# A change to a kernel

A Trainium2 kernel in Tile. Each change is traced through the code before it is run; then its result is given, and at the end why.

## The inputs

From the reference program:

~~~python
D_MODEL = 1024
BATCH = 1
SEQ = 512
DEPTH = 2
DEC_BATCH = 1
DEC_SEQ = 32
PAST_LEN = 256
CHUNK = 64
N_EVEN = (DEPTH + 1) // 2
N_ODD = DEPTH // 2
PLE_DIM = 256
RMS_EPS = 1e-6
A_WIDTH = 512
A_CONV = 3
B_WIDTH = 512
S5_GROUP = 16
S5_GROUPS = B_WIDTH // S5_GROUP
S5_STATE = 64
S5_BLOCK = 128
C_HEADS = 8
C_HEAD_DIM = 64
C_WIDTH = C_HEADS * C_HEAD_DIM
Q_BLOCK = 128
D_HEADS = 8
D_WIDTH = 512
D_HEAD_DIM = D_WIDTH // D_HEADS
GMLP_CHUNK = 128
D_FF = 2816
FFN_CONV = 3
EVEN_IN = 3 * A_WIDTH + B_WIDTH
ODD_IN = 3 * C_WIDTH + C_HEADS + 2 * D_WIDTH
MASK_VALUE = -1e30
kernel_name = "hybrid_streaming_encoder_step"
_first_inputs = setup_inputs
_narrow_inputs = setup_inputs
~~~

The reference program's inputs, by name, type and shape:

~~~text
x_prompt: float32 [1, 512, 1024]
x_sample: float32 [1, 32, 1024]
p_prompt: float32 [2, 1, 512, 256]
p_sample: float32 [2, 1, 32, 256]
cache_conv_a: float32 [1, 1, 2, 512]
state_ssm_re: float32 [1, 1, 32, 64]
state_ssm_im: float32 [1, 1, 32, 64]
cache_k: float32 [1, 1, 256, 8, 64]
cache_v: float32 [1, 1, 256, 8, 64]
cache_logf: float32 [1, 1, 256, 8]
cache_ffn_conv: float32 [2, 1, 2, 5632]
g_mix_pre: float32 [2, 1024]
g_mix_post: float32 [2, 1024]
g_ffn_pre: float32 [2, 1024]
g_ffn_post: float32 [2, 1024]
w_even_in: float32 [1, 1024, 2048]
w_conv_a: float32 [1, 3, 512]
s5_a_re: float32 [1, 32, 64]
s5_a_im: float32 [1, 32, 64]
s5_log_dt: float32 [1, 32]
s5_b_re: float32 [1, 32, 64, 16]
s5_b_im: float32 [1, 32, 64, 16]
s5_c_re: float32 [1, 32, 16, 64]
s5_c_im: float32 [1, 32, 16, 64]
s5_d: float32 [1, 32, 16]
w_glu: float32 [1, 512, 512]
w_even_out: float32 [1, 1024, 1024]
w_odd_in: float32 [1, 1024, 2568]
b_forget: float32 [1, 8]
w_spatial: float32 [1, 8, 128, 128]
b_spatial: float32 [1, 8, 128]
g_gmlp_v: float32 [1, 512]
w_odd_out: float32 [1, 1024, 1024]
w_ffn_up: float32 [2, 1024, 5632]
w_ffn_conv: float32 [2, 3, 5632]
w_ffn_down: float32 [2, 2816, 1024]
w_ple: float32 [2, 256, 1024]
w_ple_gate: float32 [2, 1024, 1024]
~~~

## The kernel

This version passes the check below. Parts that the changes do not touch are left out, as marked.

~~~python
from contextlib import ExitStack
import numpy as np
import concourse.bass as bass
import concourse.tile as tile
from concourse import mybir
from concourse._compat import with_exitstack
F32 = mybir.dt.float32
F32R = mybir.dt.float32r
I32 = mybir.dt.int32
AF = mybir.ActivationFunctionType
OP = mybir.AluOpType
PSUM = bass.MemoryType.PSUM
D = 1024
SEQ = 512
DEC = 32
T = SEQ + 2 + DEC
S0 = SEQ + 2
HALVES = ((0, 256), (256, T - 256))
NUP = 44
NG = 22
FF_PARTS = ((0, 8), (8, 16), (16, 22))
M = 137
# ... lines 23 to 27 left out
PC = {}
# ... lines 29 to 39 left out
def units():
    u = [("w_even_in", i, 8) for i in range(16)]
    u += [("w_glu", i, 8) for i in range(2)]
    u += [("w_even_out", i, 8) for i in range(8)]
    for layer in range(2):
        for p, (a, b) in enumerate(FF_PARTS):
            u += [("w_up%d" % layer, i, 8) for i in range(2 * a, 2 * b)]
            u += [("w_down%d_%d" % (layer, p), i, b - a) for i in range(8)]
        u += [("w_ple%d" % layer, i, 8) for i in range(2)]
# ... lines 49 to 55 stand in the diff
    nc = tc.nc
    vec, act, pool_e, pe = nc.vector, nc.scalar, nc.gpsimd, nc.tensor
    const = ctx.enter_context(tc.tile_pool(name="const", bufs=1))
    main = ctx.enter_context(tc.tile_pool(name="main", bufs=1))
    small = ctx.enter_context(tc.tile_pool(name="small", bufs=2))
# ... lines 61 to 79 stand in the diff
    ucur = [0]
    def take(n):
        i = ucur[0]
        ucur[0] += n
        return list(range(i, i + n))
    def mm_job(ps, u, ks, xh, xl, c0, n, k0=0):
        wh, wl = loaded[u]
        last = len(ks) - 1
        for i, k in enumerate(ks):
            h_ = xh[:, k, c0:c0 + n]
# ... lines 90 to 108 stand in the diff
            mm_job(ps, us[i], range(K), xh, xl, off, w)
            consume(half, i, ps[:, :w])
            if i == n - 1 and after[half] is not None:
                after[half]()
    prm = const.tile([128, NPRM], F32, tag="prm", name="prm")
    nc.sync.dma_start(prm, A["prm"])
    cst = const.tile([128, NCST], F32, tag="cst", name="cst")
    nc.gpsimd.dma_start(cst, A["cst"])
    ident = cst[:, 0:128]
    mask_p = cst[:, 128:256]
    mask_s = cst[:, 256:288]
# ... lines 120 to 133 stand in the diff
    def new_h():
        return main.tile([128, 8, T], F32, tag="h", name="h")
    def src_x(half):
        return Xh, Xl, HALVES[half][0]
    class Stat:
        def __init__(self, half):
            self.half, self.ss = half, None
        def add(self, src, scale=None):
# ... lines 142 to 165 stand in the diff
            rB = small.tile([128, T - 256], F32, tag="rB%d" % self.half, name="rB")
            act.activation(rB[:, :w], rp[:, :w], AF.Copy)
            return rB[:, :w]
    def split_x(k, c0, n, src, g=None):
        xh_, xl_ = Xh[:, k, c0:c0 + n], Xl[:, k, c0:c0 + n]
        act.activation(xh_, src, AF.Copy, scale=1.0 if g is None else g)
        if g is None:
            vec.tensor_tensor(xl_, src, xh_, op=OP.subtract)
        else:
            vec.scalar_tensor_tensor(xl_, src, g, xh_, op0=OP.mult, op1=OP.subtract)
    def residual(half, h, y, gpost, rB, gnext, want_stat):
# ... lines 177 to 183 stand in the diff
        if want_stat:
# ... lines 185 to 210 stand in the diff
        def conv_w(tap, ct):
            return P("conv_f", (layer * 3 + tap) * NUP + ct)
        st = [Stat(0), Stat(1)]
        for p, (f0, f1) in enumerate(FF_PARTS):
            gt = [[ff.tile([128, 8, w], F32R, tag="g%d%s" % (half, s), name="g%s" % s, bufs=1)
                   for s in "hl"] for half, (_, w) in enumerate(HALVES)]
            def c_up(half, i, ps, f0=f0, gt=gt):
                w = HALVES[half][1]
                f, kind = f0 + i // 2, i % 2
# ... lines 220 to 232 stand in the diff
                vec.scalar_tensor_tensor(t, U[:, 1:1 + w], conv_w(1, ct), t, op0=OP.mult, op1=OP.add)
                vec.scalar_tensor_tensor(t, U[:, 0:w], conv_w(0, ct), t, op0=OP.mult, op1=OP.add)
                if half == 1:
                    fo = fout[:, layer, ct].rearrange("p (a b) -> p a b", a=2)
                    pool_e.tensor_copy(fo[:, 0], U[:, 256:258])
                    pool_e.tensor_copy(fo[:, 1], U[:, w:w + 2])
                if kind == 0:
                    act.activation(t, t, AF.Gelu_apprx_tanh)
                    cg[half][f] = t
                else:
                    g = cg[half].pop(f)
                    vec.tensor_tensor(g, g, t, op=OP.mult)
# ... lines 245 to 254 stand in the diff
                    vec.tensor_tensor(yk, yk, ps, op=OP.add)
                if p == len(FF_PARTS) - 1:
# ... lines 257 to 267 stand in the diff
            nc.sync.dma_start(dbg["h_ffn%d" % layer], h)
        praw = ff.tile([128, 2, T], F32, tag="g0l", name="praw", bufs=1)
        nc.sync.dma_start(praw, A["p"][layer])
        phl = ff.tile([128, 2, 2, T], F32R, tag="g1l", name="phl", bufs=1)
        ph, pl = phl[:, 0], phl[:, 1]
        act.activation(ph, praw, AF.Copy)
        vec.tensor_tensor(pl, praw, ph, op=OP.subtract)
        us = take(2)
        prefetch(us[1])
        emb = []
        for half, (c0, w) in enumerate(HALVES):
# ... lines 279 to 284 left out
        st = [Stat(0), Stat(1)]
        def c_gate(half, j, ps):
            c0, w = HALVES[half]
            hk = h[:, j, c0:c0 + w]
# ... lines 289 to 292 left out
            vec.tensor_tensor(hk, hk, t, op=OP.add)
            if next_g is None:
                nc.sync.dma_start(A["o_y"][:, j, c0:c0 + w], hk)
            else:
                st[half].add(hk)
        res = [None, None]
        def a_gate(half):
            def f():
                if next_g is None:
                    return
# ... lines 303 to 320 stand in the diff
        rB = [None, None]
        rB2 = [None, None]
# ... lines 323 to 331 stand in the diff
        UUh = main.tile([128, 2, 16 * M], F32, tag="h", name="UUh")
        UU = UUh[:, 0].rearrange("p (f j m) -> p f j m", f=4, j=4)
        U4 = UUh[:, 1].rearrange("p (q m) -> p q m", q=16)
        pool_e.memset(UU[:, :, :, 128:129], 0.0)
        def c_u(half, f, ps):
            r = rB[half].rearrange("p (m j) -> p m j", j=2)
            if half == 0:
                vec.tensor_tensor(UU[:, f, :, 0:64].rearrange("p j m -> p m j"),
                                  ps.rearrange("p (m j) -> p m j", j=4),
                                  rB[0].rearrange("p (m j) -> p m j", j=4), op=OP.mult)
# ... lines 342 to 357 left out
        def ts(a, s1, op0, s2=None, op1=None, out=None):
# ... lines 359 to 390 left out
        p2 = float(np.float32(np.pi - p1).view(np.int32) & ~0xFFF)
        p2 = float(np.int32(p2).view(np.float32))
# ... lines 393 to 398 left out
        tt(q, q, OP.mult, out=q)
        sg = ts(q, -2.0, OP.mult, 1.0, OP.add, out=q)
        r2 = tt(ph, ph, OP.mult)
# ... lines 402 to 406 left out
        sv(sn, 1.0, ph, OP.add, OP.mult, out=sn)
        tt(sn, sg, OP.mult, out=sn)
        sv(cs, 1.0, sg, OP.add, OP.mult, out=cs)
        pw = s5.tile([128, 5, 2, 16], F32, tag="pw", name="pw")
        tt(mag, cs, OP.mult, out=pw[:, 1, 0])
        tt(mag, sn, OP.mult, out=pw[:, 1, 1])
# ... lines 413 to 426 left out
        e4 = (new(), new())
# ... lines 428 to 435 left out
        tt(den, d2, OP.add, out=den)
# ... lines 437 to 439 left out
        tt(fr, d2, OP.add, out=fr)
        tt(fr, den, OP.mult, out=fr)
        fi = tt(pw[:, 1, 1], ar, OP.mult)
# ... lines 443 to 470 stand in the diff
        seg = s5.tile([128, M], F32, tag="seg", name="seg")
# ... lines 472 to 486 stand in the diff
            t = pt([128, 2, 16, 16], "bt")
            vec.tensor_tensor(t[:, 0], raw[:, 0], bq(fr), op=OP.mult)
            vec.tensor_tensor(t[:, 1], raw[:, 1], bq(fi), op=OP.mult)
            vec.tensor_tensor(bb[:, 0], t[:, 0], t[:, 1], op=OP.subtract)
            vec.tensor_tensor(t[:, 0], raw[:, 1], bq(fr), op=OP.mult)
            vec.tensor_tensor(t[:, 1], raw[:, 0], bq(fi), op=OP.mult)
            vec.tensor_tensor(bb[:, 1], t[:, 0], t[:, 1], op=OP.add)
            act.activation(bb[:, 2], bb[:, 1], AF.Copy, scale=-1.0)
            act.activation(bb[:, 3], bb[:, 0], AF.Copy)
            act.activation(raw[:, 0], raw[:, 2], AF.Copy)
            act.activation(raw[:, 1], raw[:, 3], AF.Copy, scale=-1.0)
            act.activation(raw[:, 3], raw[:, 2], AF.Copy, scale=-1.0)
            act.activation(raw[:, 2], raw[:, 1], AF.Copy)
        def prep_c(tau):
            if tau == 0:
                for g in range(2):
# ... lines 503 to 519 stand in the diff
            for j in range(3):
                t = [s5.tile([128, 2, 4, 16], F32, tag="gt", name="gt", bufs=2) for _ in range(2)]
                for i in range(2):
                    p_ = pw[:, 3 - j, i, q0:q0 + 4][:, None, :, None].to_broadcast([128, 2, 4, 16])
                    vec.tensor_tensor(t[i], bb[:, 2 * i:2 * i + 2, q0:q0 + 4], p_, op=OP.mult)
                for g in range(2):
                    s = slice(g * 64, g * 64 + 64)
                    vec.tensor_tensor(G[s, :, :, j, g * 16:g * 16 + 16], t[0][s], t[1][s], op=OP.add)
# ... lines 528 to 585 left out
        def back(s):
            q0 = 2 * s
            sp = SP.pop(s)
            ps = aux.tile([128, 512], F32, tag="y", name="yp", bufs=1)
            for i in range(2):
                o = ps[:, i * M:i * M + M]
                for r in range(2):
                    pe.matmul(o, Cm[:, r, q0 + i, 1:5].rearrange("p t c -> p (t c)"), sp[:, r, i, 0:M],
                              start=(r == 0), stop=False)
# ... lines 595 to 601 stand in the diff
        for ch in range(4):
            prep_g(ch)
        def shuffle(back_):
            for blk in range(4):
                for j in range(4):
                    a = UU[blk * 32:blk * 32 + 32, :, j, :]
# ... lines 608 to 614 stand in the diff
        def c_a(half, i, ps):
            c0, w = HALVES[half]
            f, kind = i // 3, i % 3
            if kind == 0:
                gct[half] = small.tile([128, T - 256], F32, tag="gc%d" % half, name="gct", bufs=1)
                vec.tensor_tensor(gct[half][:, :w], ps, rB2[half], op=OP.mult)
            elif kind == 1:
                if half == 0:
                    XCs[f] = s5.tile([128, T + 2], F32, tag="XC", name="XC", bufs=2)
                XC = XCs[f]
                vec.tensor_tensor(XC[:, 2 + c0:2 + c0 + w], ps, gct[half][:, :w], op=OP.mult)
                if half == 0:
                    pool_e.memset(XC[:, 0:2], 0.0)
                else:
                    o, _ = PC["hist_a"]
                    pool_e.tensor_copy(XC[:, S0:S0 + 2], prm[:, o + f:o + 8:4])
                    pool_e.tensor_copy(co[:, f, 0:2], XC[:, SEQ:SEQ + 2])
                    pool_e.tensor_copy(co[:, f, 2:4], XC[:, T:T + 2])
            else:
# ... lines 634 to 640 stand in the diff
                                         op0=OP.mult, op1=OP.add)
                vec.scalar_tensor_tensor(t, XC[:, c0:c0 + w], P("conv_a", f), t,
                                         op0=OP.mult, op1=OP.add)
                vec.tensor_tensor(yv, yv, t, op=OP.mult)
        def a_a(half):
            def f():
                c0, w = HALVES[half]
                for k in range(4):
                    split_x(k, c0, w, ya[:, k, c0:c0 + w])
            return f
        def each(n):
            if n % 2 == 1 and 3 <= n < 19:
# ... lines 653 to 659 stand in the diff
        GG = [s5.tile([128, 4, 4 * M], F32R, tag="E", name="GG", bufs=2) for _ in range(2)]
        Uf = UUh[:, 0].rearrange("p (f x) -> p f x", f=4)
        for f in range(4):
            act.activation(GG[0][:, f], Uf[:, f], AF.Copy)
            vec.tensor_tensor(GG[1][:, f], Uf[:, f], GG[0][:, f], op=OP.subtract)
        z = zero.rearrange("p (a b) -> p a b", a=4)
        act.activation(Xh[:, 4:8, SEQ:S0], z, AF.Copy)
        act.activation(Xl[:, 4:8, SEQ:S0], z, AF.Copy)
        us = take(2)
        prefetch(us[1])
        for jh in range(2):
# ... lines 671 to 677 stand in the diff
                tv = t.rearrange("p (j m) -> p j m", j=2)
                for a, b, m0, m1 in ((0, SEQ, 0, 128), (S0, T, SS0, M)):
                    xh_ = Xh[:, 4 + o, a:b].rearrange("p (m j) -> p j m", j=4)[:, 2 * jh:2 * jh + 2]
                    xl_ = Xl[:, 4 + o, a:b].rearrange("p (m j) -> p j m", j=4)[:, 2 * jh:2 * jh + 2]
# ... lines 682 to 690 stand in the diff
            return aux.tile([128, 512], F32, tag="sc", name="sc", bufs=2)
        kT, qT, vT, VD, uT = [at.tile([128, 4, T], F32, tag=n, name=n) for n in ("kT", "qT", "vT", "VD", "uT")]
        VT = at.tile([128, 4, 512], F32, tag="VT", name="VT")
        VS = at.tile([32, 2, 512], F32, tag="VS", name="VS")
        kS = at.tile([128, 4, 288], F32, tag="kS", name="kS")
        vC = at.tile([128, 2, 512], F32, tag="vC", name="vC")
        ws = at.tile([128, 8, 128], F32, tag="ws", name="ws")
        bs = at.tile([128, 4, 128], F32, tag="bs", name="bs")
        F = at.tile([8, 2, SEQ], F32, tag="F", name="F")
# ... lines 700 to 710 left out
        pool_e.affine_select(ws, ws, pattern=[[0, 8], [1, 128]], compare_op=OP.is_ge, fill=0.0, base=0,
                             channel_multiplier=-1)
        lf = at.tile([8, T], F32, tag="lf", name="lf")
        st = [Stat(0), Stat(1)]
        def c_in(half, i, ps):
# ... lines 716 to 724 left out
            vec.scalar_tensor_tensor(o, ps, 0.125 if dst is qT else 1.0, rB[half], op0=OP.mult, op1=OP.mult)
            if dst is kT and half == 1:
                pool_e.tensor_copy(kS[:, j, 256:288], kT[:, j, S0:T])
            if i == 3 and half == 1:
                nc.sync.dma_start(A["o_k"], kT)
            if i == 12 and half == 1:
                nc.sync.dma_start(A["o_v"], vT)
                to_tokens(vT, VT, VS[:, 0])
# ... lines 733 to 739 stand in the diff
                    if half == 1:
                        nc.sync.dma_start(A["o_gv"], VD[:, :, S0:T])
        def to_tokens(src, dst, dst_s):
            for b in range(5):
                a, n = (b * 128, 128) if b < 4 else (S0, DEC)
                ps = sc()
                for i in range(4):
                    pe.transpose(ps[:n, i * 128:i * 128 + 128], src[:, i, a:a + n], ident)
                act.activation(dst[:, b] if b < 4 else dst_s, ps[:n], AF.Copy)
        def forget():
            x = lf[:, :]
            a, b = [at.tile([8, T], F32, tag="pT", name="ab", bufs=2) for _ in range(2)]
# ... lines 752 to 777 left out
        def softmax(S, n):
# ... lines 779 to 781 left out
            act.activation(S[:, :n], S[:, :n], AF.Exp, bias=mx[:, 1:2], accum_out=mx[:, 2:3])
            vec.reciprocal(mx[:, 3:4], mx[:, 2:3])
            dg = at.tile([128, 128], F32, tag="dg", name="dg", bufs=2)
            vec.tensor_scalar(dg, ident, mx[:, 3:4], None, op0=OP.mult)
            return dg
        Gb = {}
        av = {}
        def attend(i, b):
            n = (b + 1) * 128
# ... lines 791 to 801 stand in the diff
                vec.scalar_tensor_tensor(S[:, :n], Gb[h_][:, :n], fq[:, b, h_:h_ + 1], ps[:, :n],
                                         op0=OP.add, op1=OP.add)
                vec.tensor_tensor(S[:, b * 128:n], S[:, b * 128:n], mask_p, op=OP.add)
                dg = softmax(S, n)
                pp = aux.tile([128, 512], F32, tag="pp", name="pp", bufs=1)
                for k in range(b + 1):
# ... lines 808 to 820 stand in the diff
                ps = sc()
                pe.matmul(ps[:, 0:288], sel[:, g], Fs[:, 1], start=True, stop=True)
                G_ = at.tile([128, SEQ], F32, tag="Gb", name="Gb", bufs=3)
                act.activation(G_[:, 0:288], ps[:, 0:288], AF.Copy)
                ps = sc()
                for r in range(4):
                    i, hh = divmod(4 * g + r, 2)
                    s = slice(hh * 64, hh * 64 + 64)
                    pe.matmul(ps[32 * r:32 * r + 32, 0:288], qT[s, i, S0:T], kS[s, i], start=True, stop=True,
                              tile_position=(hh * 64, 32 * r))
                S = at.tile([128, SEQ], F32, tag="S", name="S", bufs=3)
# ... lines 832 to 835 left out
                pp = aux.tile([128, 512], F32, tag="pp", name="pp", bufs=1)
                for k, n in ((0, 128), (1, 128), (2, 32)):
                    pe.matmul(pp[:n, k * 128:k * 128 + 128], S[:, k * 128:k * 128 + n], dg, start=True, stop=True)
                pT = at.tile([128, SEQ], F32, tag="pT", name="pT", bufs=2)
                act.activation(pT[:, 0:256], pp[:, 0:256], AF.Copy)
                act.activation(pT[0:32, 256:384], pp[0:32, 256:384], AF.Copy)
                if g == 0:
                    av_ = aux.tile([128, 512], F32, tag="av", name="av", bufs=1)
                for r in range(4):
                    h_ = 4 * g + r
                    i, hh = divmod(h_, 2)
                    for k in range(3):
                        n = 128 if k < 2 else 32
                        v_ = vC[:, k] if k < 2 else VS[:, 0]
                        pe.matmul(av_[hh * 64:hh * 64 + 64, i * 32:i * 32 + 32], v_[:, h_ * 64:h_ * 64 + 64],
# ... lines 851 to 915 stand in the diff
    pad = np.zeros((2, D), np.float32)
    def feat(x):
        return np.ascontiguousarray(x.T.reshape(-1, 128, x.shape[0]).transpose(1, 0, 2))
    A["x"] = feat(np.concatenate([f["x_prompt"][0], pad, f["x_sample"][0]]))
    A["p"] = np.stack([feat(np.concatenate([f["p_prompt"][l, 0], pad[:, :256], f["p_sample"][l, 0]]))
                       for l in range(2)])
    def blocks(w, cols=None):
        K, N = w.shape
        b = w.reshape(K // 128, 128, N // 128, 128).transpose(2, 1, 0, 3)
        return np.ascontiguousarray(b if cols is None else b[cols])
    def quads(w):
        b = blocks(w)
        n, _, k, _ = b.shape
# ... lines 929 to 997 left out
def host_results(o):
# ... lines 999 to 1003 left out
    ff = o["o_ffn"].transpose(1, 3, 2, 0).reshape(2, 1, 4, 2 * NG * 128)
# ... lines 1005 to 1016 left out
    A = {n: nc.dram_tensor("in_" + n, a.shape, F32, kind="ExternalInput").ap() for n, a in H.items()}
    for n, shape in OUTS.items():
        A[n] = nc.dram_tensor("out_" + n, shape, F32, kind="ExternalOutput").ap()
# ... lines 1020 to 1024 left out
~~~

## The check

Each version is built for the chip and then run in the instruction-level simulator with its race detector on. The run must end, and the outputs must be finite and agree with the reference within bounds. A version can fail by a data race, a semaphore race, a deadlock, NaN or inf, wrong values, a read of memory that it has not written, or a refusal by the build. The simulator fills memory that was never written with NaN and refuses most reads of bytes that still belong to an earlier tile. Tile gives a tile its slot at its first write; tiles of one tag take their slots in the order in which the code first writes them, while other ready work may be reordered; a deadlock over slots is found when the kernel is built.

## Change 1, to the kernel above

~~~diff
--- before.py
+++ after.py
@@ -49,7 +49,7 @@
         u += [("w_gate%d" % layer, i, 8) for i in range(8)]
         if layer == 0:
             u += [("w_odd_in", i, 8) for i in range(21)]
-            u += [("w_odd_out", i, 8) for i in range(8)]
+            u += [("w_odd_out", i, 8) for _ in range(2) for i in range(8)]
     return u
 @with_exitstack
 def trunk_kernel(ctx: ExitStack, tc: tile.TileContext, A: dict, dbg=None):
@@ -61,19 +61,21 @@
     mm = ctx.enter_context(tc.tile_pool(name="mm", bufs=4, space=PSUM))
     ulist = units()
     loaded = []
-    wsc = {}
-    def wscope(stack, name, n, bufs, raws):
-        wsc["pool"] = stack.enter_context(tc.tile_pool(name=name, bufs=bufs))
-        wsc["raws"], wsc["end"] = raws, len(loaded) + n
-        wsc["ahead"] = 2 if bufs > 5 else 1
+    wmain = ctx.enter_context(tc.tile_pool(name="wmain", bufs=4))
+    wsc = {"extra": None, "n": 0, "end": 0}
+    def wscope(n, extra=None):
+        wsc["extra"], wsc["n"], wsc["end"] = extra, 0, wsc["end"] + n
     def prefetch(i):
-        wpool = wsc["pool"]
         while len(loaded) <= min(i, wsc["end"] - 1):
+            n, ex = wsc["n"], wsc["extra"]
+            wsc["n"] += 1
+            wp = ex if ex is not None and n // 4 % 2 else wmain
+            rp, rb = (ex, 1) if ex is not None and n % 3 == 2 else (wmain, 2)
             name, idx, K = ulist[len(loaded)]
-            raw = wpool.tile([128, 8, 128], F32, tag="raw", name="raw", bufs=wsc["raws"])
+            raw = rp.tile([128, 8, 128], F32, tag="raw", name="raw", bufs=rb)
             nc.sync.dma_start(raw[:, :K], A[name][idx])
-            wh = wpool.tile([128, 8, 128], F32R, tag="wh", name="wh")
-            wl = wpool.tile([128, 8, 128], F32R, tag="wl", name="wl")
+            wh = wp.tile([128, 8, 128], F32R, tag="wh", name="wh", bufs=4)
+            wl = wp.tile([128, 8, 128], F32R, tag="wl", name="wl", bufs=4)
             act.activation(wh[:, :K], raw[:, :K], AF.Copy)
             vec.tensor_tensor(wl[:, :K], raw[:, :K], wh[:, :K], op=OP.subtract)
             loaded.append((wh, wl))
@@ -90,19 +92,22 @@
             pe.matmul(ps[:, :n], wh[:, k0 + i, :], h_, start=(i == 0), stop=False)
             pe.matmul(ps[:, :n], wh[:, k0 + i, :], xl[:, k, c0:c0 + n], start=False, stop=False)
             pe.matmul(ps[:, :n], wl[:, k0 + i, :], h_, start=False, stop=(i == last))
-    def phase(n, K, src, consume, delta=4, after=(None, None), each=None):
+    def phase(n, K, src, consume, delta=4, after=(None, None), each=None, halves=(0, 1), ahead=2):
         us = take(n)
-        seq = []
-        for i in range(n + delta):
-            if i < n:
-                seq.append((0, i))
-            if i >= delta:
-                seq.append((1, i - delta))
+        if len(halves) == 1:
+            seq = [(halves[0], i) for i in range(n)]
+        else:
+            seq = []
+            for i in range(n + delta):
+                if i < n:
+                    seq.append((0, i))
+                if i >= delta:
+                    seq.append((1, i - delta))
         for m_, (half, i) in enumerate(seq):
             if each is not None:
                 each(m_)
-            if half == 0:
-                prefetch(us[i] + wsc["ahead"])
+            if half == halves[0]:
+                prefetch(us[i] + ahead)
             c0, w = HALVES[half]
             ps = mm.tile([128, 512], F32, tag="mm", name="ps")
             xh, xl, off = src(half)
@@ -120,14 +125,16 @@
     ones = const.tile([128, 1], F32, tag="ones", name="ones")
     vec.memset(ones, 1.0)
     mhalf = const.tile([128, 4], F32, tag="mhalf", name="mhalf")
-    vec.memset(mhalf, -0.5)
     zero = const.tile([128, 8], F32, tag="zero", name="zero")
     vec.memset(zero, 0.0)
+    act.activation(mhalf, zero[:, 0:4], AF.Gelu_apprx_tanh)
+    vec.memset(mhalf, -0.5)
     def P(name, j=0, n=1):
         o, _ = PC[name]
         return prm[:, o + j:o + j + n]
-    hcs = const.tile([128, 2, NUP, 4], F32, tag="hcs", name="hcs")
-    nc.gpsimd.dma_start(hcs[:, :, :, 2:4], A["cache_ffn"])
+    hca = const.tile([128, NUP, 2], F32, tag="hca", name="hca")
+    hcs = const.tile([128, 2, NUP, 2], F32, tag="hcs", name="hcs")
+    nc.gpsimd.dma_start(hcs, A["cache_ffn"])
     fout = const.tile([128, 2, NUP, 4], F32, tag="fout", name="fout")
     Xh = main.tile([128, 8, T], F32R, tag="xh", name="Xh")
     Xl = main.tile([128, 8, T], F32R, tag="xl", name="Xl")
@@ -142,24 +149,24 @@
             w = HALVES[self.half][1]
             first = self.ss is None
             t = small.tile([128, T - 256], F32, tag="ss%d" % self.half if first else "sq", name="sq",
-                           bufs=1 if first else 2)
+                           bufs=1 if first else 3)
             act.activation(t[:, :w], src, AF.Square)
             if first:
                 self.ss = t
             else:
                 vec.tensor_tensor(self.ss[:, :w], self.ss[:, :w], t[:, :w], op=OP.add)
-        def fin(self, nfeat, aux, tag):
+        def fin(self, nfeat, alloc):
             w = HALVES[self.half][1]
             starts = (0, 128) if self.half == 0 else (0, 128, w - 128)
             nb = len(starts)
-            pc = aux.tile([128, 512], F32, tag=tag, name="pc")
+            pc = alloc()
             for b, s in enumerate(starts):
                 pe.matmul(pc[:, b:b + 1], self.ss[:, s:s + 128], ones, start=True, stop=True)
             mc = small.tile([128, 4], F32, tag="mc", name="mc")
             vec.tensor_scalar(mc[:, :nb], pc[:, :nb], 1.0 / nfeat, EPS, op0=OP.mult, op1=OP.add)
             rc = small.tile([128, 4], F32, tag="rc", name="rc")
             pool_e.tensor_tensor(rc[:, :nb], mc[:, :nb], mhalf[:, :nb], op=OP.pow)
-            rp = aux.tile([128, 512], F32, tag=tag, name="rp")
+            rp = alloc()
             for b, s in enumerate(starts):
                 pe.matmul(rp[:, s:s + 128], rc[:, b:b + 1].to_broadcast([128, 128]), ident,
                           start=True, stop=True)
@@ -177,7 +184,7 @@
         c0, w = HALVES[half]
         st = Stat(half)
         for k in range(8):
-            yk, hk = y[:, k, c0:c0 + w], h[:, k, c0:c0 + w]
+            yk, hk = y[:, k], h[:, k, c0:c0 + w]
             vec.scalar_tensor_tensor(yk, yk, P(gpost[0], gpost[1] * 8 + k), rB, op0=OP.mult, op1=OP.mult)
             vec.tensor_tensor(hk, hk, yk, op=OP.add)
             split_x(k, c0, w, hk, None if gnext is None else P(gnext[0], gnext[1] * 8 + k))
@@ -185,26 +192,35 @@
             for k in range(8):
                 st.add(h[:, k, c0:c0 + w])
         return st
-    def tail(layer, h, out_name, next_g):
-        fs = ExitStack()
-        wscope(fs, "wf%d" % layer, 18 + NUP + 24, 7, 3)
-        ff = fs.enter_context(tc.tile_pool(name="ff%d" % layer, bufs=2))
-        aux = fs.enter_context(tc.tile_pool(name="fa%d" % layer, bufs=2, space=PSUM))
-        y = ff.tile([128, 8, T], F32, tag="y", name="y", bufs=1)
-        rB = [None, None]
+    def out_proj(layer, h, y, alloc, rB, halves, each=None):
         st = [Stat(0), Stat(1)]
         def c_out(half, j, ps):
-            c0, w = HALVES[half]
-            yk = y[:, j, c0:c0 + w]
-            act.activation(yk, ps, AF.Copy)
-            st[half].add(ps)
+            act.activation(y[half][:, j], ps, AF.Copy)
+            st[half].add(y[half][:, j])
         def a_out(half):
             def f():
-                r = st[half].fin(D, aux, "st")
-                s2 = residual(half, h, y, ("g_mix_post", layer), r, ("g_ffn_pre", layer), True)
-                rB[half] = s2.fin(D, aux, "st")
+                r = st[half].fin(D, alloc)
+                s2 = residual(half, h, y[half], ("g_mix_post", layer), r, ("g_ffn_pre", layer), True)
+                rB[half] = s2.fin(D, alloc)
             return f
-        phase(8, 8, src_x, c_out, after=(a_out(0), a_out(1)))
+        phase(8, 8, src_x, c_out, delta=6, after=(a_out(0), a_out(1)), halves=halves, each=each)
+    def tail(layer, h, rB, halves, next_g):
+        fs = ExitStack()
+        ff = fs.enter_context(tc.tile_pool(name="ff%d" % layer, bufs=2))
+        wscope(8 + 2 * NG + 24 + 10, fs.enter_context(tc.tile_pool(name="wf%d" % layer, bufs=4)))
+        aux = fs.enter_context(tc.tile_pool(name="fa%d" % layer, bufs=2, space=PSUM))
+        def alloc():
+            return aux.tile([128, 512], F32, tag="st", name="st")
+        prefetch(ucur[0] + 2)
+        if h is None:
+            h = new_h()
+            for c0, w in HALVES:
+                nc.sync.dma_start(h[:, :, c0:c0 + w], A["x"][:, :, c0:c0 + w])
+        def new_y():
+            return [ff.tile([128, 8, w], F32, tag="y%d" % i, name="y", bufs=1)
+                    for i, (_, w) in enumerate(HALVES)]
+        out_proj(layer, h, new_y(), alloc, rB, halves)
+        y = new_y()
         if dbg is not None and "h_mix%d" % layer in dbg:
             nc.sync.dma_start(dbg["h_mix%d" % layer], h)
         cg = [{}, {}]
@@ -220,13 +236,13 @@
                 ct = f + NG * kind
                 U = ff.tile([128, T - 254], F32, tag="U", name="U", bufs=3)
                 vec.tensor_tensor(U[:, 2:2 + w], ps, rB[half], op=OP.mult)
-                hist = hcs[:, layer, ct]
+                hist = hca[:, ct]
                 if half == 0:
                     pool_e.memset(U[:, 0:2], 0.0)
-                    pool_e.tensor_copy(hist[:, 0:2], U[:, 256:258])
+                    pool_e.tensor_copy(hist, U[:, 256:258])
                 else:
-                    pool_e.tensor_copy(U[:, 0:2], hist[:, 0:2])
-                    pool_e.tensor_copy(U[:, 258:260], hist[:, 2:4])
+                    pool_e.tensor_copy(U[:, 0:2], hist)
+                    pool_e.tensor_copy(U[:, 258:260], hcs[:, layer, ct])
                 t = ff.tile([128, T - 256], F32, tag="ct%d" % kind, name="t", bufs=2)
                 t = t[:, :w]
                 act.activation(t, U[:, 2:2 + w], AF.Copy, scale=conv_w(2, ct))
@@ -245,10 +261,9 @@
                     gh, gl = gt[half]
                     act.activation(gh[:, f - f0], g, AF.Copy)
                     vec.tensor_tensor(gl[:, f - f0], g, gh[:, f - f0], op=OP.subtract)
-            phase(2 * (f1 - f0), 8, src_x, c_up)
+            phase(2 * (f1 - f0), 8, src_x, c_up, delta=6)
             def c_down(half, j, ps, p=p):
-                c0, w = HALVES[half]
-                yk = y[:, j, c0:c0 + w]
+                yk = y[half][:, j]
                 if p == 0:
                     act.activation(yk, ps, AF.Copy)
                 else:
@@ -257,11 +272,11 @@
                     st[half].add(yk)
             def a_down(half):
                 def f():
-                    r = st[half].fin(D, aux, "st")
-                    residual(half, h, y, ("g_ffn_post", layer), r, None, False)
+                    r = st[half].fin(D, alloc)
+                    residual(half, h, y[half], ("g_ffn_post", layer), r, None, False)
                 return f
             last = p == len(FF_PARTS) - 1
-            phase(8, f1 - f0, lambda half, gt=gt: (gt[half][0], gt[half][1], 0), c_down,
+            phase(8, f1 - f0, lambda half, gt=gt: (gt[half][0], gt[half][1], 0), c_down, delta=6,
                   after=(a_down(0), a_down(1)) if last else (None, None))
         nc.sync.dma_start(A["o_ffn"][:, layer], fout[:, layer])
         if dbg is not None and "h_ffn%d" % layer in dbg:
@@ -303,18 +318,24 @@
                 c0, w = HALVES[half]
                 for k in range(8):
                     split_x(k, c0, w, h[:, k, c0:c0 + w], P(next_g[0], next_g[1] * 8 + k))
-                res[half] = st[half].fin(D, aux, "st")
+                res[half] = st[half].fin(D, alloc)
             return f
-        phase(8, 8, src_x, c_gate, after=(a_gate(0), a_gate(1)))
+        phase(8, 8, src_x, c_gate, delta=6, after=(a_gate(0), a_gate(1)))
         if dbg is not None and "h_out%d" % layer in dbg:
             nc.sync.dma_start(dbg["h_out%d" % layer], h)
         fs.close()
-        return res
+        return h, res
     def mixer_even(h):
         ms = ExitStack()
-        wscope(ms, "wm0", 18, 4, 2)
         s5 = ms.enter_context(tc.tile_pool(name="s5", bufs=1))
         aux = ms.enter_context(tc.tile_pool(name="s5p", bufs=1, space=PSUM))
+        def alloc():
+            return aux.tile([128, 512], F32, tag="st", name="st")
+        Ec = s5.tile([128, 16, M], F32, tag="E", name="Ec", bufs=2)
+        Es = s5.tile([128, 16, M], F32, tag="E", name="Es", bufs=2)
+        Bm = s5.tile([128, 2, 16, 128], F32, tag="Bm", name="Bm")
+        Cm = s5.tile([128, 2, 16, 5, 32], F32, tag="Cm", name="Cm")
+        Tm = s5.tile([128, 16, 128], F32, tag="Tm", name="Tm")
         def pt(shape, name):
             return s5.tile(shape, F32, tag="pt", name=name, bufs=4)
         st = [Stat(0), Stat(1)]
@@ -323,9 +344,10 @@
         for half, (c0, w) in enumerate(HALVES):
             for k in range(8):
                 split_x(k, c0, w, h[:, k, c0:c0 + w], P("g_mix_pre", k))
+        for half, (c0, w) in enumerate(HALVES):
             for k in range(8):
                 st[half].add(h[:, k, c0:c0 + w])
-            rB[half] = st[half].fin(D, aux, "st")
+            rB[half] = st[half].fin(D, alloc)
             t = s5.tile([128, T - 256], F32, tag="rs%d" % half, name="rB2")
             act.activation(t[:, :w], rB[half], AF.Square)
             rB2[half] = t[:, :w]
@@ -443,28 +465,30 @@
         tt(zr, ai, OP.mult, out=d2)
         tt(fi, d2, OP.subtract, out=fi)
         tt(fi, den, OP.mult, out=fi)
-        Ec = s5.tile([128, 16, M], F32, tag="E", name="Ec", bufs=2)
-        Es = s5.tile([128, 16, M], F32, tag="E", name="Es", bufs=2)
-        pool_e.tensor_copy(Ec[:, :, 0], e4[0])
-        pool_e.tensor_copy(Es[:, :, 0], e4[1])
+        pool_e.memset(Cm, 0.0)
+        pool_e.memset(Tm, 0.0)
+        ya = s5.tile([128, 4, T], F32, tag="ya", name="ya")
+        et = ya.rearrange("p f t -> p (f t)")[:, 0:2048].rearrange("p (a q m) -> p a q m", a=2, q=16)
+        vec.tensor_copy(Ec[:, :, 0], e4[0])
+        vec.tensor_copy(Es[:, :, 0], e4[1])
         for b in range(7):
             k = 1 << b
-            t = [pt([128, 16, 64], "et") for _ in range(2)]
-            a0, a1 = t[0][:, :, :k], t[1][:, :, :k]
-            n0, n1 = t[0][:, :, 0], t[1][:, :, 0]
+            en = vec if b < 6 else pool_e
+            a0, a1 = et[:, 0, :, :k], et[:, 1, :, :k]
+            n0, n1 = et[:, 0, :, 0], et[:, 1, :, 0]
             x0, x1 = Ec[:, :, k - 1], Es[:, :, k - 1]
-            pool_e.tensor_tensor(n0, x0, x0, op=OP.mult)
-            pool_e.tensor_tensor(n1, x1, x1, op=OP.mult)
-            pool_e.tensor_tensor(n0, n0, n1, op=OP.add)
-            pool_e.tensor_scalar(n0, n0, -0.5, 1.5, op0=OP.mult, op1=OP.add)
-            pool_e.tensor_tensor(x0, x0, n0, op=OP.mult)
-            pool_e.tensor_tensor(x1, x1, n0, op=OP.mult)
+            vec.tensor_tensor(n0, x0, x0, op=OP.mult)
+            vec.tensor_tensor(n1, x1, x1, op=OP.mult)
+            vec.tensor_tensor(n0, n0, n1, op=OP.add)
+            vec.tensor_scalar(n0, n0, -0.5, 1.5, op0=OP.mult, op1=OP.add)
+            vec.tensor_tensor(x0, x0, n0, op=OP.mult)
+            vec.tensor_tensor(x1, x1, n0, op=OP.mult)
             fc = Ec[:, :, k - 1:k].to_broadcast([128, 16, k])
             fs_ = Es[:, :, k - 1:k].to_broadcast([128, 16, k])
             for o, x, y, op in ((Ec, Ec, Es, OP.subtract), (Es, Es, Ec, OP.add)):
-                pool_e.tensor_tensor(a0, x[:, :, 0:k], fc, op=OP.mult)
-                pool_e.tensor_tensor(a1, y[:, :, 0:k], fs_, op=OP.mult)
-                pool_e.tensor_tensor(o[:, :, k:2 * k], a0, a1, op=op)
+                en.tensor_tensor(a0, x[:, :, 0:k], fc, op=OP.mult)
+                en.tensor_tensor(a1, y[:, :, 0:k], fs_, op=OP.mult)
+                en.tensor_tensor(o[:, :, k:2 * k], a0, a1, op=op)
         for o, v in ((Ec, 1.0), (Es, 0.0)):
             pool_e.memset(o[:, :, 128:129], v)
             pool_e.tensor_copy(o[:, :, SS0:M], o[:, :, 0:8])
@@ -472,15 +496,10 @@
         vec.memset(seg, 1.0)
         vec.memset(seg[:, 0:1], 0.0)
         vec.memset(seg[:, 128:129], 0.0)
-        Bm = s5.tile([128, 2, 16, 128], F32, tag="Bm", name="Bm")
-        Cm = s5.tile([128, 2, 16, 5, 32], F32, tag="Cm", name="Cm")
-        Tm = s5.tile([128, 16, 128], F32, tag="Tm", name="Tm")
         bc = UUh[:, 1]
         raw = bc[:, 0:1024].rearrange("p (a q c) -> p a q c", a=4, q=16)
         bb = bc[:, 1024:2048].rearrange("p (a q c) -> p a q c", a=4, q=16)
         nc.gpsimd.dma_start(raw, A["s5_bc"])
-        pool_e.memset(Cm, 0.0)
-        pool_e.memset(Tm, 0.0)
         def bq(v, *shape):
             return v[:, :, None].to_broadcast([128, 16, 16])
         def prep_b():
@@ -503,17 +522,18 @@
                     act.activation(Cm[g * 64:g * 64 + 64, :, :, 0, g * 16:g * 16 + 16],
                                    raw[g * 64:g * 64 + 64, 0:2], AF.Copy)
                 return
-            t = [pt([128, 2, 16, 16], "ct") for _ in range(2)]
+            t = [s5.tile([128, 2, 16, 16], F32, tag="XC", name="ct", bufs=2) for _ in range(2)]
             for i in range(2):
                 p_ = pw[:, tau, i][:, None, :, None].to_broadcast([128, 2, 16, 16])
-                vec.tensor_tensor(t[i], raw[:, 2 * i:2 * i + 2], p_, op=OP.mult)
+                pool_e.tensor_tensor(t[i], raw[:, 2 * i:2 * i + 2], p_, op=OP.mult)
             for g in range(2):
                 s = slice(g * 64, g * 64 + 64)
-                vec.tensor_tensor(Cm[s, :, :, tau, g * 16:g * 16 + 16], t[0][s], t[1][s], op=OP.add)
+                pool_e.tensor_tensor(Cm[s, :, :, tau, g * 16:g * 16 + 16], t[0][s], t[1][s], op=OP.add)
         def prep_g(ch):
             q0 = 4 * ch
             G = pt([128, 2, 4, 4, 32], "G")
-            pool_e.memset(G, 0.0)
+            act.activation(G.rearrange("p a b c d -> p (a b c d)"),
+                           zero[:, 0:1].to_broadcast([128, 1024]), AF.Copy)
             for g in range(2):
                 s = slice(g * 64, g * 64 + 64)
                 act.activation(G[s, :, :, 3, g * 16:g * 16 + 16], bb[s, 0:2, q0:q0 + 4], AF.Copy)
@@ -595,7 +615,7 @@
                 pe.matmul(o, Tm[:, q0 + i], U4[:, q0 + i], start=False, stop=True)
             act.activation(U4[:, q0:q0 + 2].rearrange("p q m -> p (q m)"), ps[:, 0:2 * M],
                            AF.Gelu_apprx_tanh)
-        phase(4, 8, src_x, c_u, delta=2)
+        phase(4, 8, src_x, c_u, delta=2, ahead=1)
         prep_b()
         for tau in range(5):
             prep_c(tau)
@@ -608,7 +628,6 @@
                     b = U4[j * 32:j * 32 + 32].rearrange("p (f b) m -> p f b m", b=4)[:, :, blk, :]
                     nc.sync.dma_start(a if back_ else b, b if back_ else a)
         shuffle(False)
-        ya = s5.tile([128, 4, T], F32, tag="ya", name="ya")
         XCs = {}
         co = s5.tile([128, 4, 4], F32, tag="co", name="co")
         gct = [None, None]
@@ -634,7 +653,7 @@
                 XC = XCs[f]
                 yv = ya[:, f, c0:c0 + w]
                 vec.tensor_tensor(yv, ps, rB[half], op=OP.mult)
-                t = small.tile([128, T - 256], F32, tag="sq", name="t", bufs=2)
+                t = small.tile([128, T - 256], F32, tag="sq", name="t", bufs=3)
                 t = t[:, :w]
                 act.activation(t, XC[:, 2 + c0:2 + c0 + w], AF.Copy, scale=P("conv_a", 8 + f))
                 vec.scalar_tensor_tensor(t, XC[:, 1 + c0:1 + c0 + w], P("conv_a", 4 + f), t,
@@ -653,7 +672,7 @@
                 front((n - 3) // 2)
             if n % 2 == 1 and 7 <= n < 23:
                 back((n - 7) // 2)
-        phase(12, 8, src_x, c_a, delta=2, after=(a_a(0), a_a(1)), each=each)
+        phase(12, 8, src_x, c_a, delta=2, after=(a_a(0), a_a(1)), each=each, ahead=1)
         nc.sync.dma_start(A["o_conva"], co)
         nc.sync.dma_start(A["o_ssm"], so)
         shuffle(True)
@@ -671,7 +690,7 @@
             for o in range(4):
                 ps = mm.tile([128, 512], F32, tag="mm", name="ps")
                 mm_job(ps, us[o // 2], range(4), GG[0], GG[1], jh * 2 * M, 2 * M, k0=4 * (o % 2))
-                t = small.tile([128, 2 * M], F32, tag="sq", name="t", bufs=2)
+                t = small.tile([128, 2 * M], F32, tag="sq", name="t", bufs=3)
                 act.activation(t, ps[:, 0:2 * M], AF.Tanh, scale=0.5)
                 vec.scalar_tensor_tensor(t, t, 1.0, Uf[:, o, jh * 2 * M:(jh + 1) * 2 * M],
                                          op0=OP.add, op1=OP.mult)
@@ -682,9 +701,9 @@
                     act.activation(xh_, tv[:, :, m0:m1], AF.Copy, scale=0.5)
                     vec.scalar_tensor_tensor(xl_, tv[:, :, m0:m1], 0.5, xh_, op0=OP.mult, op1=OP.subtract)
         ms.close()
-    def mixer_odd(rB):
+    def mixer_odd(h, rB):
         ms = ExitStack()
-        wscope(ms, "wm1", 21, 4, 2)
+        wscope(29)
         at = ms.enter_context(tc.tile_pool(name="at", bufs=1))
         aux = ms.enter_context(tc.tile_pool(name="atp", bufs=1, space=PSUM))
         def sc():
@@ -733,7 +752,7 @@
             if dst is VD:
                 st[half].add(o)
                 if j == 3:
-                    r = st[half].fin(512, aux, "av")
+                    r = st[half].fin(512, sc)
                     for k in range(4):
                         o = VD[:, k, c0:c0 + w]
                         vec.scalar_tensor_tensor(o, o, P("g_gmlp", k), r, op0=OP.mult, op1=OP.mult)
@@ -791,11 +810,13 @@
             for hh in range(2):
                 h_ = 2 * i + hh
                 s = slice(hh * 64, hh * 64 + 64)
-                if b == 0:
+                if b % 2 == 0:
+                    m = n + 128
                     ps = sc()
-                    pe.matmul(ps, ident[0:8, h_:h_ + 1].to_broadcast([8, 128]), F[:, 1], start=True, stop=True)
+                    pe.matmul(ps[:, :m], ident[0:8, h_:h_ + 1].to_broadcast([8, 128]), F[:, 1, :m],
+                              start=True, stop=True)
                     Gb[h_] = at.tile([128, SEQ], F32, tag="Gb", name="Gb", bufs=3)
-                    act.activation(Gb[h_], ps, AF.Copy)
+                    act.activation(Gb[h_][:, :m], ps[:, :m], AF.Copy)
                 ps = sc()
                 pe.matmul(ps[:, :n], qT[s, i, b * 128:n], kT[s, i, 0:n], start=True, stop=True)
                 S = at.tile([128, SEQ], F32, tag="S", name="S", bufs=3)
@@ -808,13 +829,15 @@
                     pe.matmul(pp[:, k * 128:k * 128 + 128], S[:, k * 128:k * 128 + 128], dg, start=True, stop=True)
                 pT = at.tile([128, SEQ], F32, tag="pT", name="pT", bufs=2)
                 act.activation(pT[:, :n], pp[:, :n], AF.Copy)
-                if b == 0 and hh == 0:
+                hb = b // 2
+                if b % 2 == 0 and hh == 0:
                     av[i] = aux.tile([128, 512], F32, tag="av", name="av", bufs=1)
+                o = (b % 2) * 128
                 for k in range(b + 1):
-                    pe.matmul(av[i][s, b * 128:n], VT[:, k, h_ * 64:h_ * 64 + 64], pT[:, k * 128:k * 128 + 128],
+                    pe.matmul(av[i][s, o:o + 128], VT[:, k, h_ * 64:h_ * 64 + 64], pT[:, k * 128:k * 128 + 128],
                               start=(k == 0), stop=(k == b), tile_position=(0, hh * 64))
-            if b == 3:
-                act.activation(qT[:, i, 0:SEQ], av.pop(i), AF.Copy)
+            if b % 2 == 1:
+                act.activation(qT[:, i, hb * 256:hb * 256 + 256], av.pop(i)[:, 0:256], AF.Copy)
         def attend_s():
             av_ = None
             for g in range(2):
@@ -851,65 +874,75 @@
                                   pT[:n, k * 128 + 32 * r:k * 128 + 32 * r + 32],
                                   start=(k == 0), stop=(k == 2), tile_position=(0, hh * 64))
             act.activation(qT[:, :, S0:T], av_[:, 0:128].rearrange("p (i q) -> p i q", i=4), AF.Copy)
-        def gmlp():
-            VN = at.tile([128, 4, 512], F32, tag="vT", name="VN")
-            to_tokens(VD, VN, VS[:, 1])
-            for i in range(4):
-                ps = sc()
-                p2 = aux.tile([128, 512], F32, tag="pp", name="pp", bufs=1)
-                for hh in range(2):
-                    h_ = 2 * i + hh
-                    s = slice(hh * 64, hh * 64 + 64)
-                    d = slice(h_ * 64, h_ * 64 + 64)
-                    for c in range(4):
-                        pe.matmul(ps[s, c * 128:c * 128 + 128], VN[:, c, d], ws[:, h_], start=True, stop=True,
-                                  tile_position=(0, hh * 64))
-                    pe.matmul(p2[s, 0:32], VS[:, 1, d], ws[0:32, h_, 0:32], start=True, stop=True,
+        def gmlp(i, half):
+            ps = sc()
+            for hh in range(2):
+                h_ = 2 * i + hh
+                s = slice(hh * 64, hh * 64 + 64)
+                d = slice(h_ * 64, h_ * 64 + 64)
+                for c in range(2):
+                    pe.matmul(ps[s, c * 128:c * 128 + 128], VN[:, 2 * half + c, d], ws[:, h_],
+                              start=True, stop=True, tile_position=(0, hh * 64))
+                if half == 1:
+                    pe.matmul(ps[s, 256:288], VS[:, 1, d], ws[0:32, h_, 0:32], start=True, stop=True,
                               tile_position=(0, hh * 64))
-                t = at.tile([128, SEQ], F32, tag="S", name="t", bufs=3)
-                vec.tensor_tensor(t.rearrange("p (c t) -> p c t", c=4), ps.rearrange("p (c t) -> p c t", c=4),
-                                  bs[:, i][:, None, :].to_broadcast([128, 4, 128]), op=OP.add)
-                vec.tensor_tensor(uT[:, i, 0:SEQ], uT[:, i, 0:SEQ], t, op=OP.mult)
-                t = at.tile([128, SEQ], F32, tag="S", name="t", bufs=3)
-                vec.tensor_tensor(t[:, 0:32], p2[:, 0:32], bs[:, i, 0:32], op=OP.add)
-                vec.tensor_tensor(uT[:, i, S0:T], uT[:, i, S0:T], t[:, 0:32], op=OP.mult)
-        todo = [(attend, (i, b)) for i in range(4) for b in range(4)] + [(attend_s, ())]
+            t = at.tile([128, SEQ], F32, tag="S", name="t", bufs=3)
+            vec.tensor_tensor(t[:, 0:256].rearrange("p (c t) -> p c t", c=2),
+                              ps[:, 0:256].rearrange("p (c t) -> p c t", c=2),
+                              bs[:, i][:, None, :].to_broadcast([128, 2, 128]), op=OP.add)
+            u_ = uT[:, i, half * 256:half * 256 + 256]
+            vec.tensor_tensor(u_, u_, t[:, 0:256], op=OP.mult)
+            if half == 1:
+                vec.tensor_tensor(t[:, 256:288], ps[:, 256:288], bs[:, i, 0:32], op=OP.add)
+                vec.tensor_tensor(uT[:, i, S0:T], uT[:, i, S0:T], t[:, 256:288], op=OP.mult)
+        def split(half, k):
+            c0, w = HALVES[half]
+            src = qT if k < 4 else uT
+            split_x(k, c0, w, src[:, k % 4, c0:c0 + w])
+        todo = [(attend, (i, b)) for i in range(4) for b in range(2)]
         def each(n):
             if n >= 28 and todo:
                 f, a = todo.pop(0)
                 f(*a)
-        phase(21, 8, src_x, c_in, delta=2, each=each)
-        while todo:
-            f, a = todo.pop(0)
+        phase(21, 8, src_x, c_in, delta=2, each=each, ahead=1)
+        for f, a in todo:
             f(*a)
-        gmlp()
-        for half, (c0, w) in enumerate(HALVES):
-            for k in range(4):
-                split_x(k, c0, w, qT[:, k, c0:c0 + w])
-            for k in range(4):
-                split_x(4 + k, c0, w, uT[:, k, c0:c0 + w])
+        VN = at.tile([128, 4, 512], F32, tag="vT", name="VN")
+        to_tokens(VD, VN, VS[:, 1])
+        for i in range(4):
+            gmlp(i, 0)
+        for k in range(8):
+            split(0, k)
+        todo = [(attend, (i, b)) for i in range(4) for b in (2, 3)] + [(attend_s, ())]
+        todo += [(gmlp, (i, 1)) for i in range(4)]
+        def each2(n):
+            for _ in range(2):
+                if todo:
+                    f, a = todo.pop(0)
+                    f(*a)
+        r2 = [None, None]
+        yA = at.tile([128, 8, 256], F32, tag="VD", name="yA")
+        out_proj(1, h, [yA, None], sc, r2, (0,), each=each2)
+        for f, a in todo:
+            f(*a)
+        for k in range(8):
+            split(1, k)
         ms.close()
+        return r2
+    wscope(18)
+    prefetch(0)
     h = new_h()
     for half, (c0, w) in enumerate(HALVES):
         for k0 in (0, 4):
             nc.sync.dma_start(h[:, k0:k0 + 4, c0:c0 + w], A["x"][:, k0:k0 + 4, c0:c0 + w])
-    if dbg is not None and "tail_only" in dbg:
-        for half, (c0, w) in enumerate(HALVES):
-            for k in range(8):
-                split_x(k, c0, w, h[:, k, c0:c0 + w])
-        take(18)
-        wsc["end"] = 0
-        loaded.extend([None] * 18)
-        tail(0, h, "w_even_out", ("g_mix_pre", 1))
-        return
+        if half == 0:
+            prefetch(1)
     mixer_even(h)
-    h = new_h()
-    nc.sync.dma_start(h, A["x"])
-    rB = tail(0, h, "w_even_out", ("g_mix_pre", 1))
+    h, rB = tail(0, None, [None, None], (0, 1), ("g_mix_pre", 1))
     if dbg is not None and "layer0" in dbg:
         return
-    mixer_odd(rB)
-    tail(1, h, "w_odd_out", None)
+    rB = mixer_odd(h, rB)
+    tail(1, h, rB, (1,), None)
 def host_arrays(inp):
     f = {k: np.asarray(v) for k, v in inp.items()}
     A = {}
~~~

### Trace

1. Hunks in order.
 - `units`: `w_odd_out` listed twice.
 - Weight pools: one `wmain` (raw 2, wh 4, wl 4), plus an optional `extra` pool; `wscope` ends are cumulative.
 - `phase`: gains `halves` and `ahead`.
 - Constants: Gelu into `mhalf` before its memset; `hcs` shrinks, `hca` is new.
 - `Stat`: `sq` has 3 slots; `fin` takes `alloc`.
 - `residual`, `out_proj`, `tail`: `y` becomes two tiles, `y0` and `y1`; delta 6.
 - `mixer_even`: early tile() calls, `et` inside `ya`, E tables mostly on vec, `prep_c` temporaries in tag `XC`, G cleared by act.
 - `mixer_odd`: attention in column halves, `gmlp(i, half)`, half 0 of the output projection inside the mixer.
 - Driver: prefetches early, passes h and rB on.

2. Unit counts. `units` gives 16+2 for even; then 8+44+24+2+8 = 86; then 21+8+8 = 37, with 78 for layer 1. Scopes: 18; 18+86 = 104; 104+29 = 133; 133+86 = 219. The list has 18+86+37+78 = 219. `mixer_odd` takes 21+8 = 29, and the second eight `w_odd_out` fall to tail 1. The indices agree, and `min(i, wsc["end"] - 1)` keeps prefetch within its scope.

3. Weight slots without `extra`: wh has 4. In `c_a`, delta 2 and ahead 1, trip (0,i) loads i+1 and needs the slot of i-3. (1,i-3) comes before (0,i) in seq. The single-half `out_proj` has i to i+2 live, three slots. Closed.

4. Weight slots in the tail: `n // 4 % 2` alternates groups of four, so unit n reuses unit n-8's slot. With delta 6 and ahead 2, (0,i) asks for i+2, which needs i-6, while (1,i-6) follows (0,i). At i=6, unit 8 needs unit 0, whose half 1 is not issued yet. Is this a deadlock? The write of unit 8's `wh` waits for the matmuls of (1,0). Those need unit 0, `Xh` and an `mm` slot. The only `mm` tile written between is (0,6), which needs unit 6, already loaded, and the consumers need U, ct0 and ct1, none of which depend on unit 8. The slot is claimed at the first write and other ready work may go ahead, so (0,6) and (1,0) run and unit 8 follows. At i=15 unit 17 waits on unit 9 the same way. No cycle; only a later load. The raws (two in `wmain`, one in `extra` at n%3==2) free after the split, which frees once wh does.

5. ct0 has two slots, with `cg[half][f] = t` held to the next kind. Delta 6 is even, so order is (0,even),(1,even),(0,odd),(1,odd): two live at most. U is transient. Closes.

6. Tail space, bytes per partition, before padding: Xh, Xl and h are 17,472, 17,472 and 17,536 (UUh sets the `h` tag), 52,480. small, without the tiny `mc` and `rc`: sq 3, ss 2, rB 4, gc 2, eleven times 1,160 = 12,760. wmain: 10 tiles of 4,096 = 40,960. extra: 9 tiles = 36,864. y0+y1 = 17,472. g tags: 2·8,192+2·9,280 = 34,944. U 3·1,168 = 3,504. ct0 and ct1: 4·1,160 = 4,640. Sum 203,624. The Trainium skill gives about 208 KiB, so about 9,200 remain. Constants: fout 1,408, hcs 704, hca 352, cst at least 1,152, prm at least 264 floats; perhaps 6 KB. NPRM, NCST and the tiles in lines 279 to 292 are left out, so the total cannot be completed; what is printed fits.

7. PSUM: mm 4; odd adds sc 2, pp 1, av 1, total 8, and `fin` uses `sc`, adding none. Tail adds 2. In even, `st` has one slot, and `pc` is last read by `mc` before `rp` is written. Closes.

8. `et`: `ya` holds 4·546 = 2,184 floats and 2·16·64 = 2,048 are used. At b=6, k=64 fills m. n0 shares m=0 with a0, but n0's last read (`x1` times n0) comes before a0's write. `c_a` writes `ya` later in code, so Tile orders it. E's two slots go Ec, Es, then GG, each 2,192 floats.

9. `prep_c` temporaries are 512 floats in an `XC` slot of 548; each pair is dead after the adds, and `XCs` come later. GpSimd touches only SBUF here. G: 2·4·4·32 = 1,024 matches the broadcast of `zero`, memset at the top. `Cm` and `Tm` memsets precede every printed write of them.

10. `hca`: half 0 of ct writes `hist` before half 1 reads it, in each layer. `hcs` takes the DMA of the old two-column slice's shape. `mhalf` ends at -0.5 as its last write is the memset.

11. `attend`: b=0 writes Gb columns 0:256, and b=0,1 read 128 and 256; b=2 writes 512, b=2,3 read 384 and 512. `av[i]` takes columns 0:128 and 128:256, both halves of the partitions, then the act copies 0:256 to `hb * 256`. Is a finished column lost when the odd b starts a group in that bank? The Trainium skill says `first_mm` clears bits, not data, and the earlier groups are complete. The overwrite of qT 0:256 by attend(i,1) hits none of attend(i,2)'s queries at 256:384, nor `attend_s`, which reads S0:T.

12. Does half 0 have its inputs at `each` n=28? (1,12), which fills VT, is seq index 2+24+1 = 27. The early attends, b=0,1, need less of F than before. Eight pops fit n=28 to 41.

13. `gmlp`: half 0 uses VN chunks 0,1; half 1 uses chunks 2,3 and `ps[s, 256:288]`, 288 columns in one bank, each group start and stop at once. VN and `VS[:, 1]` are made before `gmlp(i, 0)`. t columns 256:288 fit SEQ.

14. `yA` is 2,048 floats in tag VD, whose tile is 2,184. VD's last readers are the o_gv DMA and `to_tokens(VD, VN, ...)`, both before the first `c_out`. `split(0, k)` writes Xh 0:256 after all `c_in` matmuls; `split(1, k)` writes 256:546 after attends and gmlp half 1. `residual` for half 0 rewrites only 0:256. `each2` runs two of 13 entries per trip, seven trips suffice of eight.

15. Lifetime of `r2[0]`: rB0 has two slots. Allocations in odd: incoming rB, gmlp r, out_proj r, s2. Each third one finds its predecessor's readers earlier in code. The next rB0 is in `a_down(0)` of tail 1, taking the other slot while s2 is already past its `c_up` uses. Tail 1's `out_proj` runs half 1 only, setting `rB[1]`. In tail 1 the first `new_y` makes a `y0` never written; with slots given at first write it claims none, and the second y0 gets it. h carries half 0's residual and half 1's follows, so `c_up` reads both halves normalized.

16. `y = new_y()` after `out_proj`: `c_down` at p=0 writes y first, after residual's readers. `tail(0, None, ...)` loads h before residual uses it; its slot waits for UUh's readers.

17. Weighing. No fault found. Riskiest access is unit i+2 taking the slot of i-6 in the tail, closed by (1,i-6) depending on nothing behind that write. Remaining doubt: tail space with unprinted tiles, left-out callers of `fin` or tag `sq`, and the unwritten `y0`. The forecast is a pass.

Verdict before the run: it passes the check (chance of passing: 80 in 100).

### Result

The version passed the check.

## Why change 1 passed

A near version deadlocked:

~~~text
DeadlockException: Deadlock detected!
Tile Gb_9713 (needed by I-9714, InstActivation from kernel.py::816) is waiting for a slot of tag 'Gb' (without tag= or offset=, a tile's tag is its name) of pool 'at' (bufs=3); all of that tag's slots are held by Gb_9517, Gb_9539, Gb_9691.
Tile sc_9760 (needed by I-9761, InstMatmult from kernel.py::818) is waiting for a slot of tag 'sc' (without tag= or offset=, a tile's tag is its name) of pool 'atp' (bufs=2); all of that tag's slots are held by sc_9711, sc_9715.
[cut]
~~~

From that version to this one (the hunks that bear on the fault; 8 others are left out):

~~~diff
--- before.py
+++ after.py
@@ -810,9 +811,11 @@
                 h_ = 2 * i + hh
                 s = slice(hh * 64, hh * 64 + 64)
-                if b == 0:
+                if b % 2 == 0:
+                    m = n + 128
                     ps = sc()
-                    pe.matmul(ps, ident[0:8, h_:h_ + 1].to_broadcast([8, 128]), F[:, 1], start=True, stop=True)
+                    pe.matmul(ps[:, :m], ident[0:8, h_:h_ + 1].to_broadcast([8, 128]), F[:, 1, :m],
+                              start=True, stop=True)
                     Gb[h_] = at.tile([128, SEQ], F32, tag="Gb", name="Gb", bufs=3)
-                    act.activation(Gb[h_], ps, AF.Copy)
+                    act.activation(Gb[h_][:, :m], ps[:, :m], AF.Copy)
                 ps = sc()
                 pe.matmul(ps[:, :n], qT[s, i, b * 128:n], kT[s, i, 0:n], start=True, stop=True)
@@ -899,5 +902,5 @@
         todo = [(attend, (i, b)) for i in range(4) for b in range(2)]
         def each(n):
-            if n >= 27 and todo:
+            if n >= 28 and todo:
                 f, a = todo.pop(0)
                 f(*a)
~~~

The change splits each head pair's attention. Columns b = 0, 1 run first for all four pairs, and b = 2, 3 run later, beside the output projection. The place most easily broken is tag `Gb`, with `bufs=3`. A tile written only at b = 0 would have to live until b = 3, so eight heads would hold eight tiles.

`if b % 2 == 0:` keeps it right. `Gb[h_]` is rewritten at b = 0 for b = 0, 1 and again at b = 2 for b = 2, 3, with `m = n + 128` giving 256 and 512 columns. The order (i,0),(i,1) then leaves two tiles live, within three slots.

The near version had `if b == 0:`. Heads 0, 1 and 2 likely hold Gb_9517, Gb_9539 and Gb_9691, and head 3's Gb_9713 waits. Their last readers are attends traced later. Those need `sc` tiles first written after I-9761's, while sc_9711 and sc_9715 likely wait on Gb_9713 itself. The rule on slots and first-write order comes from the check's text; the held slots come from the message.

In the starting kernel `if b == 0:` was safe because `for i in range(4) for b in range(4)` finished a pair before the next began.

On a chip. No chip run of this version is shown, and a pass in the simulator leaves that open.

The trace in hindsight. No single step decided it; step 17 forecast a pass without counting the slots where the real risk lay. Step 11 counted `Gb` columns (256 and 512 written; 128 to 512 read) but not the live tiles of tag `Gb` against its three slots. Step 17 named the weight slots as riskiest. The pass settles the tail's space, left open in step 6 with a guessed "perhaps 6 KB", and the unwritten `y0` of step 15.

Step 12's index 27 for (1,12) also justifies `if n >= 28 and todo:`. The near version's 27 would call attend before that trip's `to_tokens(vT, VT, VS[:, 0])`, likely a second fault (not run), since the deadlock stopped the build. The passing version does not have it.

To carry over. When a loop over (i, b) is split so that the later b run after all i, count for each tag the tiles written at the first b and still read at the later ones, against that tag's `bufs`.
